# Two layers of sparse attention, gated recurrence and pooling, with output projections

A Trainium2 kernel in Tile, and a series of changes to it. Each change is traced through the code, then its result is given.

Each layer normalises and transposes 592 token rows (meta, prompt and sample) into `xh`/`xl`, and projects them with weights that `prefetch` loads through `nc.sync` and splits into high and low parts. `index` keeps the best keys of a query tile by repeated `max` and `match_replace`; `attend` then forms the softmax, transposes it and multiplies it by the values in the one `psv` bank, with a prompt tile's last 16 keys added by `rest`. A recurrence (`lru`), a pooling branch and the attention are gated, mixed and projected back onto the rows. `Side` queues emit steps of `lru`, `index` and `attend` between projections, in proportion to the time passed to `spend`. The framework gives tiles their slots and derives every semaphore from reads and writes in code order.

## The inputs

The reference program's inputs, by name, type and shape:

~~~text
x_prompt: float32 [1, 512, 1024]
x_sample: float32 [1, 64, 1024]
cache_k: float32 [2, 1, 256, 8, 64]
cache_v: float32 [2, 1, 256, 8, 64]
cache_kidx: float32 [2, 1, 256, 64]
state_conv: float32 [2, 1, 3, 512]
state_lru: float32 [2, 1, 512]
state_pool: float32 [2, 1, 15, 512]
meta_tokens: float32 [16, 1024]
norm_g: float32 [2, 1024]
w_in: float32 [2, 1024, 7492]
conv_w: float32 [2, 4, 512]
conv_b: float32 [2, 512]
lru_wa: float32 [2, 8, 64, 64]
lru_ba: float32 [2, 512]
lru_wx: float32 [2, 8, 64, 64]
lru_bx: float32 [2, 512]
lru_lambda: float32 [2, 512]
pool_w: float32 [2, 4, 128, 128]
pool_scale: float32 [2, 512]
w_branch_out: float32 [2, 3, 512, 1024]
w_out: float32 [2, 1024, 1024]
final_norm_g: float32 [1024]
~~~

## The kernel

This version passes the check below.

~~~python
from contextlib import ExitStack
import numpy as np
import concourse.bacc as bacc
import concourse.bass as bass
import concourse.tile as tile
from concourse import mybir
from concourse.bass_utils import run_bass_kernel_spmd
F32 = mybir.dt.float32
F32R = mybir.dt.float32r
BF16 = mybir.dt.bfloat16
AF = mybir.ActivationFunctionType
ALU = mybir.AluOpType
L = 2
D = 1024
NM = 16
SEQ = 512
NP = NM + SEQ
NS = 64
NT = NP + NS
PAST = 256
NH = 8
EPS = 1e-6
MASKED = -3.0e38
TAKEN = -3.3e38
SWAP = [i ^ 8 if i < 16 else i for i in range(32)]
TILES = [(0, 128), (128, 128), (256, 128), (384, 128), (512, 80)]
NPRM = 112
O_CW, O_CB, O_BA, O_BX, O_LAM, O_PS, O_H0, O_CS, O_PH = 0, 16, 20, 24, 28, 32, 36, 40, 52
LOOK_DMA = 6
LOOK_SPLIT = 3
NRAW = 3
NSPL = 3
RATE_LRU = 0.4
RATE_ATT = 0.43
class Side:
    def __init__(self, rate):
        self.rate = rate
        self.queues = []
        self.credit = 0.0
    def add(self, gen):
        self.queues.append(gen)
    def spend(self, ns):
        self.credit = self.credit + ns * self.rate if self.queues else 0.0
        while self.credit > 0 and self.queues:
            self.step()
    def step(self):
        try:
            self.credit -= next(self.queues[0])
        except StopIteration:
            self.queues.pop(0)
    def drain(self):
        while self.queues:
            self.step()
def build(ctx, tc, ap):
    nc = tc.nc
    pool = lambda name, bufs, **kw: ctx.enter_context(tc.tile_pool(name=name, bufs=bufs, **kw))
    const = pool("const", 1)
    lay = pool("lay", 1)
    xp = pool("xp", 1)
    big = pool("big", 3)
    yp = pool("yp", 1)
    wraw = pool("wraw", NRAW)
    wspl = pool("wspl", NSPL)
    tmp = pool("tmp", 1)
    ep = pool("ep", 3)
    sm = pool("sm", 6)
    lp = pool("lp", 2)
    psa = pool("psa", 3, space=bass.MemoryType.PSUM)
    psq = pool("psq", 2, space=bass.MemoryType.PSUM)
    psm = pool("psm", 2, space=bass.MemoryType.PSUM)
    psv = pool("psv", 1, space=bass.MemoryType.PSUM)
    dram = pool("dram", 1, space=bass.MemoryType.DRAM)
    ident = const.tile([128, 128], F32)
    rope_c = const.tile([128, NT], F32)
    rope_s = const.tile([128, NT], F32)
    rcnt = const.tile([128, 4, 15], F32)
    prm = const.tile([128, L, NPRM], F32)
    mhalf = const.tile([128, 1], F32)
    nc.gpsimd.memset(mhalf, -0.5)
    vrem = const.tile([128, 4, 4, 128], F32)
    nc.gpsimd.memset(vrem, 0.0)
    qiz = const.tile([128, 4, 128], F32)
    nc.gpsimd.memset(qiz, 0.0)
    hb = const.tile([128, L, 8], F32)
    psh = const.tile([128, L, 4], F32)
    sp = const.tile([128, 2, L, 4], F32)
    def setup_params():
        nc.vector.tensor_scalar(hb, prm[:, :, O_BA:O_BA + 8], 0.5, None, op0=ALU.mult)
        nc.vector.tensor_scalar(psh, prm[:, :, O_PS:O_PS + 4], 0.5, None, op0=ALU.mult)
        lam = prm[:, :, O_LAM:O_LAM + 4]
        t = [const.tile([128, L, 4], F32, name=f"spt{i}") for i in range(6)]
        nc.vector.scalar_tensor_tensor(t[0], lam, -1.0, lam, op0=ALU.mult, op1=ALU.max)
        nc.scalar.activation(t[1], t[0], AF.Exp, scale=-1.0)
        nc.vector.tensor_scalar(t[2], t[1], 2.0, None, op0=ALU.add)
        nc.vector.reciprocal(t[2], t[2])
        nc.vector.tensor_mul(t[2], t[2], t[1])
        nc.vector.tensor_mul(t[3], t[2], t[2])
        nc.vector.tensor_scalar(t[4], t[3], 1.0 / 17, 1.0 / 15, op0=ALU.mult, op1=ALU.add)
        for n in (13, 11, 9, 7, 5, 3, 1):
            nc.vector.tensor_mul(t[4], t[4], t[3])
            nc.vector.tensor_scalar(t[4], t[4], 1.0 / n, None, op0=ALU.add)
        nc.vector.scalar_tensor_tensor(t[4], t[4], 2.0, t[2], op0=ALU.mult, op1=ALU.mult)
        nc.vector.tensor_scalar(t[5], lam, -1.0, 0.0, op0=ALU.mult, op1=ALU.max)
        nc.vector.tensor_add(t[4], t[4], t[5])
        nc.vector.tensor_scalar(sp[:, 0], t[4], 4.0, None, op0=ALU.mult)
        nc.vector.tensor_scalar(sp[:, 1], t[4], -4.0, None, op0=ALU.mult)
    side = Side(RATE_ATT)
    side_lru = Side(RATE_LRU)
    def spend(ns):
        side_lru.spend(ns)
        side.spend(ns)
    slots = []
    for l in range(L):
        def tchunk(src, ks):
            out = []
            for a, b in ks:
                out.append((src[:, a:b, :], (b - a) * src.shape[2]))
            return out
        s_v = [tchunk(ap["wv"][l], [(0, 4), (4, 8)]), tchunk(ap["wvk"][l], [(0, 3), (3, 6), (6, 8)])]
        s_c = [[(ap["wc"][l, i], 1024)] for i in range(54)]
        s_b = [[[(ap["wb"][l, b, i], 1024)] for i in range(4)] for b in range(3)]
        s_o = [tchunk(ap["wo"][l, i], [(0, 4), (4, 8)]) for i in range(4)]
        slots.append(dict(v=s_v, c=s_c, b=s_b, o=s_o))
    C_QI, C_K, C_Q, C_XB, C_GB, C_XC, C_GC, C_GA, C_GM = 0, 2, 6, 10, 14, 18, 22, 26, 30
    def chunk_order(l):
        s = slots[l]
        o = s["v"] + [s["c"][C_QI], s["c"][C_QI + 1]]
        o += [s["c"][C_XB + g] for g in range(4)]
        o += [s["c"][C_K + g] for g in range(4)] + [s["c"][C_Q + g] for g in range(4)]
        o += [s["c"][C_GB + g] for g in range(4)]
        for n, b in enumerate((1, 2, 0)):
            if n == 1:
                for g in range(4):
                    o += [s["c"][C_XC + g], s["c"][C_GC + g]]
            if n == 2:
                o += [s["c"][C_GA + g] for g in range(4)]
            for i in range(4):
                o += [s["c"][C_GM + 8 * b + 2 * i], s["c"][C_GM + 8 * b + 2 * i + 1], s["b"][b][i]]
        o += s["o"]
        return o
    flat = []
    first = {}
    for l in range(L):
        for ch in chunk_order(l):
            first[id(ch)] = len(flat)
            flat.extend(ch)
    w_raw, w_hi, w_lo = {}, {}, {}
    done = [0, 0]
    def prefetch(i):
        while done[0] < min(i + LOOK_DMA, len(flat)):
            n = done[0]
            src, size = flat[n]
            r = wraw.tile([128, 1024], F32, name="wr")
            v = r[:, :size]
            if len(src.shape) == 3:
                v = v.rearrange("p (k c) -> p k c", k=src.shape[1])
            nc.sync.dma_start(v, src)
            w_raw[n] = r
            done[0] += 1
        while done[1] < min(i + LOOK_SPLIT, len(flat)):
            n = done[1]
            r, size = w_raw.pop(n), flat[n][1]
            h = wspl.tile([128, 1024], F32R, name="wh")
            lo = wspl.tile([128, 1024], F32R, name="wl")
            nc.scalar.activation(h[:, :size], r[:, :size], AF.Copy)
            nc.vector.tensor_sub(lo[:, :size], r[:, :size], h[:, :size].bitcast(F32))
            w_hi[n], w_lo[n] = h, lo
            done[1] += 1
    def take(ch):
        i = first[id(ch)]
        prefetch(i + len(ch) - 1)
        return [(w_hi.pop(i + n), w_lo.pop(i + n), ch[n][1]) for n in range(len(ch))]
    XTAG = ["lpa", "lpa", "pt", "sc", "rel", "lxc", "lthr", "lthi", "la", "lT"]
    XPOOL = [lp, lp] + [tmp] * 8
    def x_tiles(pre):
        t = []
        for i in range(5):
            t.append([XPOOL[2 * i + h].tile([128, 512], F32, tag=XTAG[2 * i + h], name=f"x{pre}{i}{h}")
                      for h in range(2)])
        return t
    x1 = dram.tile([NT, D], F32, name="x1")
    gb_t = {}
    def load_g(i):
        g = lay.tile([128, D], F32, name="gB", tag="gb")
        src = ap["gall"]
        nc.sync.dma_start(g, src[i:i + 1, :].broadcast_to([128, D]))
        gb_t[i] = g
    def sumsq(x, rows, ss, col, a, b):
        h = a // 512
        junk = psq.tile([128, 512], F32, name="junk", tag="qk")
        nc.scalar.activation(junk[:rows, :b - a], x[h][:rows, a - 512 * h:b - 512 * h], AF.Square,
                             accum_out=ss[:rows, col:col + 1])
    def rstd_of(ss, n, rows):
        r = sm.tile([128, 2], F32, name="rstd")
        nc.vector.tensor_scalar(r[:rows, 0:1], ss[:rows, 0:1], 1.0 / D, EPS, op0=ALU.mult, op1=ALU.add)
        for i in range(1, n):
            nc.vector.scalar_tensor_tensor(r[:rows, 0:1], ss[:rows, i:i + 1], 1.0 / D, r[:rows, 0:1],
                                           op0=ALU.mult, op1=ALU.add)
        nc.gpsimd.tensor_tensor(r[:rows, 1:2], r[:rows, 0:1], mhalf[:rows], op=ALU.pow)
        return r[:rows, 1:2]
    def scale_g(x, rows, g):
        out = []
        for h in range(2):
            xs = ep.tile([128, 512], F32, name="xs", tag="e")
            nc.gpsimd.tensor_tensor(xs[:rows], x[h][:rows], g[:rows, h * 512:h * 512 + 512], op=ALU.mult)
            out.append(xs)
        return out
    def norm_T(x, rows, col, rstd, g, xh, xl, xg=None):
        for h in range(2):
            if xg:
                xs = xg[h]
                nc.vector.tensor_scalar(xs[:rows], xs[:rows], rstd, None, op0=ALU.mult)
            else:
                xs = ep.tile([128, 512], F32, name="xs", tag="e")
                nc.vector.scalar_tensor_tensor(xs[:rows], x[h][:rows], rstd, g[:rows, h * 512:h * 512 + 512],
                                               op0=ALU.mult, op1=ALU.mult)
            p = psm.tile([128, 4, 128], F32, name="pT", tag="ms")
            for k in range(4):
                nc.tensor.transpose(p[:, k, :rows], xs[:rows, k * 128:k * 128 + 128], ident[:rows, :rows])
            dh = xh[:, 4 * h:4 * h + 4, col:col + rows]
            nc.scalar.activation(dh, p[:, :, :rows], AF.Copy)
            nc.vector.tensor_sub(xl[:, 4 * h:4 * h + 4, col:col + rows], p[:, :, :rows], dh.bitcast(F32))
    def new_xn():
        return (xp.tile([128, 8, NT], F32R, name="xh"), xp.tile([128, 8, NT], F32R, name="xl"))
    def mm3(out, pairs):
        n = len(pairs)
        for i, (a, b) in enumerate(pairs):
            nc.tensor.matmul(out, lhsT=a, rhs=b, start=(i == 0), stop=(i == n - 1))
    def t_project(ch, cols, src, evac, tiles=TILES):
        w = take(ch)
        sh, sl = src
        for t, (c0, rows) in enumerate(tiles):
            p = psa.tile([128, 512], F32, name="acc", tag="acc")
            pairs = []
            k = 0
            for hi, lo, size in w:
                for kk in range(size // cols):
                    wh, wl = hi[:, kk * cols:(kk + 1) * cols], lo[:, kk * cols:(kk + 1) * cols]
                    a, b = sh[:, k, c0:c0 + rows], sl[:, k, c0:c0 + rows]
                    pairs += [(a, wh), (b, wh), (a, wl)]
                    k += 1
            mm3(p[:rows, :cols], pairs)
            evac(t, c0, rows, p)
            spend(24 * max(cols, 256) / 2.4)
    def c_project(ch, nk, src, pieces, evac, w=None, off=0, stride=128):
        if w is None:
            w = take(ch)
        hi, lo, _ = w[0]
        sh, sl = src
        for i, (c0, n) in enumerate(pieces):
            p = psa.tile([128, 512], F32, name="acc", tag="acc")
            pairs = []
            for k in range(nk):
                wh = hi[:, k * stride + off:k * stride + off + 128]
                wl = lo[:, k * stride + off:k * stride + off + 128]
                a, b = sh[:, k, c0:c0 + n], sl[:, k, c0:c0 + n]
                pairs += [(wh, a), (wh, b), (wl, a)]
            mm3(p[:, :n], pairs)
            evac(i, c0, n, p[:, :n])
            spend(3 * nk * n / 2.4)
    FULL = [(0, 296), (296, 296)]
    def layer(l, xn, x_src, last):
        xh, xl = xn
        s = slots[l]
        C0 = NM if last else 0
        half = (NT - C0) // 2
        PIECES = [(C0, half), (C0 + half, half)]
        NC = NT - C0
        QK_ = big.tile([128, 8 * NT + 256], F32, name="QK", tag="big")
        QK = QK_[:, :8 * NT].rearrange("p (t c) -> p t c", t=8)
        VE = 5 * 512 + 3 * NT
        VI = big.tile([128, VE + 768], F32, name="VI", tag="big")
        V = VI[:, :2560].rearrange("p (t c) -> p t c", t=5)
        QI = VI[:, 2560:VE].rearrange("p (t c) -> p t c", t=3)
        qz = [QK_[:, 8 * NT:].rearrange("p (t c) -> p t c", t=2),
              VI[:, VE:VE + 256].rearrange("p (t c) -> p t c", t=2)]
        qzs = VI[:, VE + 256:].rearrange("p (t c) -> p t c", t=4)
        CH = big.tile([128, 5208], F32, name="CH", tag="big")
        kc = CH[:, 0:1024].rearrange("p (t c) -> p t c", t=4)
        cv = CH[:, 1024:2048].rearrange("p (t c) -> p t c", t=2)
        kx = CH[:, 2048:2304]
        vs = CH[:, 2304:2816]
        XB = CH[:, 2816:2816 + 4 * 598].rearrange("p (g c) -> p g c", g=4)
        prl = prm[:, l]
        bd = lay.tile([128, 2, 4, 128], F32, name="bd", tag="gb")
        pw = lay.tile([128, 4, 128], F32, name="pw")
        def late_loads():
            if l == 0:
                nc.sync.dma_start(rope_s, ap["rope"][1])
                nc.sync.dma_start(rope_c, ap["rope"][0])
                nc.sync.dma_start(prm, ap["prm"])
                nc.sync.dma_start(rcnt, ap["rcnt"])
                setup_params()
            nc.sync.dma_start(kx, ap["cxT"][l])
            nc.gpsimd.memset(bd, 0.0)
            nc.sync.dma_start(bd[0:64, :, :, 0:64], ap["lruw"][l, 0:64])
            nc.sync.dma_start(bd[64:128, :, :, 64:128], ap["lruw"][l, 64:128])
            nc.sync.dma_start(kc, ap["ckT"][l])
            nc.sync.dma_start(cv, ap["cv"][l])
            nc.sync.dma_start(pw, ap["poolw"][l])
            nc.gpsimd.memset(qz[0], 0.0)
            nc.gpsimd.memset(VI[:, VE:], 0.0)
            nc.gpsimd.memset(vs[64:128], 0.0)
            nc.gpsimd.memset(XB[:, :, 0:3], 0.0)
            nc.gpsimd.tensor_copy(XB[:, :, 531:534], prl[:, O_CS:O_CS + 12].rearrange("p (g c) -> p g c", g=4))
        wq = lay.tile([128, 5, 4], F32, name="wq")
        def rope(x, c0):
            r = x.shape[0]
            t = ep.tile([128, NT], F32, name="rt", tag="e")
            nc.vector.stream_shuffle(t[:r, c0:], x[:, c0:], SWAP)
            nc.gpsimd.tensor_tensor(t[:r, c0:], t[:r, c0:], rope_s[:r, c0:], op=ALU.mult)
            nc.gpsimd.tensor_tensor(x[:, c0:], x[:, c0:], rope_c[:r, c0:], op=ALU.mult)
            nc.vector.tensor_tensor(x[:, c0:], x[:, c0:], t[:r, c0:], op=ALU.add)
        def rotated(ch, dst, pieces):
            def ev(i, c0, n, p):
                nc.scalar.activation(dst[:, c0:c0 + n], p, AF.Copy)
            c_project(ch, 8, xn, pieces, ev)
            rope(dst, pieces[0][0])
        def indexer_keys():
            wt = ep.tile([4, NT], F32, name="wt", tag="e")
            wd = sm.tile([4, 128], F32, name="wd", bufs=1)
            def ev(t, c0, rows, p):
                ev_v(1)(t, c0, rows, p)
                st = sm.tile([128, 68], F32, name="kst", bufs=2)
                nc.scalar.activation(st[:rows], p[:rows, 256:324], AF.Copy)
                q = psm.tile([128, 4, 128], F32, name="pT", tag="ms")
                nc.tensor.transpose(q[:68, 0, :rows], st[:rows], ident[:rows, :rows])
                nc.scalar.activation(QI[0:64, 2, c0:c0 + rows], q[0:64, 0, :rows], AF.Copy)
                nc.scalar.activation(wt[:, c0:c0 + rows], q[64:68, 0, :rows], AF.Copy)
            t_project(s["v"][1], 324, xn, ev)
            rope(QI[0:64, 2], 0)
            nc.vector.tensor_copy(QI[64:128, 2], QI[0:64, 2])
            nc.sync.dma_start(ap["kx"][l], QI[0:64, 2])
            nc.gpsimd.tensor_copy(wd[:, 0:64], wt[:, NP:])
            nc.gpsimd.tensor_copy(wd[:, 64:128], wt[:, NP:])
            p = psm.tile([128, 4, 128], F32, name="pT", tag="ms")
            pw_ = p[:, 0, 0:20].rearrange("p (j h) -> p j h", j=5)
            for j in range(5):
                src = wd if j == 4 else wt[:, NM + 128 * j:NM + 128 * j + 128]
                nc.tensor.transpose(pw_[:, j], src, ident[0:4, 0:4])
            nc.scalar.activation(wq, pw_, AF.Copy)
        def out_rows(dst_p, dst_s, c0, rows, src):
            n = min(rows, NP - c0)
            nc.sync.dma_start(dst_p[c0:c0 + n], src[:n])
            if n < rows:
                nc.sync.dma_start(dst_s, src[n:rows])
        def ev_v(half_i):
            def f(t, c0, rows, p):
                a = slice(half_i * 256, half_i * 256 + 256)
                nc.scalar.activation(V[:rows, t, a], p[:rows, :256], AF.Copy)
                out_rows(ap["v_p"][l][:, a], ap["v_s"][l][:, a], c0, rows, V[:, t, a])
                if t == 4:
                    nc.sync.dma_start(vs[0:64, a], V[16:80, 4, a])
            return f
        bias = {}
        def kspan(j):
            w = NM + 128 * (j + 1)
            if w <= 512:
                return [(0, w)]
            return [(0, w // 2), (w // 2, w // 2)]
        def index(j):
            sample = j == 4
            rows = 128
            q0 = NP if sample else NM + 128 * j
            w = 320 if sample else NM + 128 * (j + 1)
            sc = tmp.tile([128, 528], F32, name="sc", tag="sc")
            spans = [(0, 320)] if sample else kspan(j)
            nq = 64 if sample else 128
            for par in range(2):
                o = 64 * par
                for z in range(0, 128, nq):
                    nc.gpsimd.tensor_copy(qiz[o:o + 64, par::2, z:z + nq], QI[o:o + 64, 0:2, q0:q0 + nq])
            for h in range(4):
                q = qiz[:, h]
                for a, n in spans:
                    p = psq.tile([128, 512], F32, name="pq", tag="qk")
                    if sample:
                        nc.tensor.matmul(p[:, 0:256], lhsT=q, rhs=kx, start=True, stop=True)
                        nc.tensor.matmul(p[:, 256:320], lhsT=q, rhs=QI[:, 2, NP:NT], start=True, stop=True)
                    else:
                        nc.tensor.matmul(p[:, :n], lhsT=q, rhs=QI[:, 2, a:a + n], start=True, stop=True)
                    wh = wq[:rows, j, h:h + 1]
                    if h == 0:
                        nc.vector.tensor_scalar(sc[:rows, a:a + n], p[:rows, :n], 0.0, wh, op0=ALU.max, op1=ALU.mult)
                    else:
                        r = tmp.tile([128, 400], F32, name="rel", tag="rel")
                        nc.scalar.activation(r[:rows, :n], p[:rows, :n], AF.Relu)
                        nc.vector.scalar_tensor_tensor(sc[:rows, a:a + n], r[:rows, :n], wh, sc[:rows, a:a + n],
                                                       op0=ALU.mult, op1=ALU.add)
                yield w * 1.1
            if not sample:
                nc.gpsimd.memset(sc[0:64, w - 64:w], MASKED)
            r0 = 64 if j == 0 else 0
            rr = slice(r0, rows)
            m8 = sm.tile([128, 8], F32, name="m8", bufs=2)
            for _ in range(10 if sample else 16):
                nc.vector.max(m8[rr], sc[rr, :w])
                nc.vector.match_replace(sc[rr, :w], m8[rr], sc[rr, :w], TAKEN)
                yield w * 2.1 + 140
            b = lp.tile([128, 528], BF16, name="bias", tag="bias")
            nc.vector.tensor_scalar(b[rr, :w], sc[rr, :w], TAKEN, -1.0e30, op0=ALU.not_equal, op1=ALU.mult)
            if j == 0:
                nc.vector.memset(b[0:64, 0:w - 64], 0.0)
                nc.vector.memset(b[0:64, w - 64:w], -1.0e30)
            bias[j] = b
            yield w
        def attend(j):
            sample = j == 4
            q0 = NP if sample else NM + 128 * j
            nq = 64 if sample else 128
            w = 320 if sample else NM + 128 * (j + 1)
            wm = w if sample else w - 16
            spans = [(0, 320)] if sample else kspan(j)
            b = bias.pop(j)
            nb = 3 if sample else j + 1
            if sample:
                for o in (0, 64):
                    nc.gpsimd.tensor_copy(qzs[o:o + 64, :, o:o + 64], QK[o:o + 64, 0:4, NP:NT])
            else:
                prem = lp.tile([128, NH, 16], F32, name="prem", tag="prem")
            pvs = {}
            P = {}
            def val(i, u):
                c = slice(u * 128, u * 128 + 128)
                if sample:
                    return cv[:, i, c] if i < 2 else vs[:, c]
                return V[:, i, c]
            def logits(units):
                T, M = {}, {}
                if not sample:
                    i = units[0] // 2
                    for o in (0, 64):
                        nc.gpsimd.tensor_copy(qz[i % 2][o:o + 64, o // 64], QK[o:o + 64, i, q0:q0 + 128])
                for u in units:
                    T[u] = lp.tile([128, 528], F32, name="lpa", tag="lpa")
                    M[u] = sm.tile([128, 4], F32, name="mn")
                for i, (a, n) in enumerate(spans):
                    ps = {}
                    for u in units:
                        p = ps[u] = psq.tile([128, 512], F32, name="pq", tag="qk")
                        if sample:
                            nc.tensor.matmul(p[:, 0:256], lhsT=qzs[:, u], rhs=kc[:, u, :], start=True, stop=True)
                            nc.tensor.matmul(p[:, 256:320], lhsT=qzs[:, u], rhs=QK[:, 4 + u, NP:NT],
                                             start=True, stop=True)
                        else:
                            nc.tensor.matmul(p[:, :n], lhsT=qz[u // 2 % 2][:, u % 2], rhs=QK[:, 4 + u // 2, a:a + n],
                                             start=True, stop=True)
                    for u in units:
                        t, mn = T[u], M[u]
                        nc.vector.tensor_tensor_reduce(t[:, a:a + n], ps[u][:, :n], b[:, a:a + n], -0.125,
                                                       3.0e38 if i == 0 else mn[:, i - 1:i], ALU.add, ALU.min,
                                                       mn[:, i:i + 1])
                i = len(spans) - 1
                for u in units:
                    t, mn = T[u], M[u]
                    nc.scalar.activation(t[:, :w], t[:, :w], AF.Exp, bias=mn[:, i:i + 1], scale=-1.0,
                                         accum_out=mn[:, 2:3])
                    nc.vector.reciprocal(mn[:, 3:4], mn[:, 2:3])
                    nc.gpsimd.tensor_scalar(t[:, :wm], t[:, :wm], mn[:, 3:4], None, op0=ALU.mult)
                    if sample:
                        nc.gpsimd.memset(t[:, w:384], 0.0)
                    else:
                        nc.gpsimd.tensor_scalar(prem[:, u], t[:, wm:w], mn[:, 3:4], None, op0=ALU.mult)
                    P[u] = t
            def values(units):
                i = units[0] if sample else units[0] // 2
                pt = tmp.tile([128, 4, 2, 128], F32, name="pt", tag="pt")
                for n, u in enumerate(units):
                    t = P.pop(u)
                    ps = psm.tile([128, 4, 128], F32, name="pT", tag="ms")
                    for k in range(nb):
                        nc.tensor.transpose(ps[:, k], t[:, 128 * k:128 * k + 128], ident)
                    if u % 2:
                        nc.vector.tensor_copy(pt[:, :nb, n], ps[:, :nb])
                    else:
                        nc.scalar.activation(pt[:, :nb, n], ps[:, :nb], AF.Copy)
                if sample:
                    if i == 0:
                        pvs[0] = psv.tile([128, 4, 128], F32, name="pv", tag="pv")
                    for k in range(nb):
                        nc.tensor.matmul(pvs[0][:, i], lhsT=val(k, i), rhs=pt[:, k, 0], start=(k == 0),
                                         stop=(k == nb - 1))
                    return
                if i % 2 == 0:
                    pvs[i // 2] = psv.tile([128, 2, 2, 128], F32, name="pv", tag="pv")
                for k in range(nb):
                    nc.tensor.matmul(pvs[i // 2][:, i % 2], lhsT=val(k, i), rhs=pt[:, k],
                                     start=(k == 0 and i % 2 == 0), stop=(k == nb - 1), skip_group_check=True)
            def half(a):
                for n in range(2):
                    o = 64 * n
                    nc.scalar.activation(QK[o:o + 64, 2 * a:2 * a + 2, q0:q0 + 128], pvs[a][o:o + 64, :, n], AF.Copy)
            def rest():
                ps = psm.tile([128, 4, 128], F32, name="pT", tag="ms")
                nc.tensor.transpose(ps[:, 0], prem.rearrange("p h c -> p (h c)"), ident)
                pr = tmp.tile([128, 128], F32, name="pr", tag="pr")
                nc.scalar.activation(pr, ps[:, 0], AF.Copy)
                p = psm.tile([128, 4, 128], F32, name="pT", tag="ms")
                for i in range(4):
                    nc.tensor.matmul(p[:, i], lhsT=vrem[:, j, i], rhs=pr, start=True, stop=True)
                a = QK[:, 0:4, q0:q0 + 128]
                nc.vector.tensor_tensor(a, p, a, op=ALU.add)
            if sample:
                for u in range(4):
                    logits([u])
                    yield w * 2.5
                    values([u])
                for o in (0, 64):
                    nc.scalar.activation(QK[o:o + 64, 0:4, NP:NT], pvs[0][o:o + 64, :, o:o + 64], AF.Copy)
            else:
                for u in range(4):
                    logits([2 * u, 2 * u + 1])
                    yield w * 2.5
                    values([2 * u, 2 * u + 1])
                    if u % 2:
                        half(u // 2)
                    yield w * 2.5
                rest()
            yield 300
        def attend_meta():
            n = NM
            mx = sm.tile([128, 3, NH], F32, name="mx", bufs=1)
            lm = sm.tile([128, NH, NM], F32, name="lm", bufs=1)
            bc = lambda a, m: a.rearrange("p (h o) -> p h o", o=1).to_broadcast([n, m, n])
            for s in range(2):
                p = psq.tile([128, 512], F32, name="pq", tag="qk")
                pr = p[:n, :4 * n].rearrange("p (h c) -> p h c", h=4)
                o = 64 * s
                for h in range(4):
                    nc.tensor.matmul(pr[:, h], lhsT=QK[o:o + 64, h, :n], rhs=QK[o:o + 64, 4 + h, :n],
                                     start=True, stop=True)
                nc.vector.tensor_reduce(mx[:n, 0, 4 * s:4 * s + 4], pr, axis=mybir.AxisListType.X, op=ALU.max)
                nc.vector.tensor_tensor(lm[:n, 4 * s:4 * s + 4], pr, bc(mx[:n, 0, 4 * s:4 * s + 4], 4),
                                        op=ALU.subtract)
            yield 1700
            nc.scalar.activation(lm[:n], lm[:n], AF.Exp, scale=0.125)
            nc.vector.tensor_reduce(mx[:n, 1], lm[:n], axis=mybir.AxisListType.X, op=ALU.add)
            nc.vector.reciprocal(mx[:n, 2], mx[:n, 1])
            nc.vector.tensor_tensor(lm[:n], lm[:n], bc(mx[:n, 2], NH), op=ALU.mult)
            yield 1000
            ps = psm.tile([128, 4, 128], F32, name="pT", tag="ms")
            pm = ps[:n, 0, :].rearrange("p (h c) -> p h c", h=NH)
            for h in range(NH):
                nc.tensor.transpose(pm[:, h], lm[:n, h], ident[:n, :n])
            lt = sm.tile([128, NH, NM], F32, name="lt", bufs=1)
            nc.vector.tensor_copy(lt[:n], pm)
            pv = psv.tile([128, 4, 128], F32, name="pv", tag="pv")
            for h in range(NH):
                o = 64 * (h % 2)
                nc.tensor.matmul(pv[o:o + 64, h // 2, :n], lhsT=V[:n, 0, h * 64:h * 64 + 64],
                                 rhs=lt[:n, 4 * (h % 2) + h // 2], start=True, stop=True)
            nc.scalar.activation(QK[:, 0:4, 0:n], pv[:, :, :n], AF.Copy)
            yield 2000
        stl = lay.tile([128, 4, 8], F32, name="stl")
        stp = lay.tile([128, 4, 30], F32, name="stp")
        def ev_pad(dst, pad):
            def f(i, c0, n, p):
                a = min(n, NP - c0)
                nc.scalar.activation(dst[:, pad + c0:pad + c0 + a], p[:, :a], AF.Copy)
                if a < n:
                    o = 2 * pad + c0 + a
                    nc.scalar.activation(dst[:, o:o + n - a], p[:, a:n], AF.Copy)
            return f
        def lru(g):
            xb = XB[:, g]
            n = 595
            xc = tmp.tile([128, 622], F32, name="lxc", tag="lxc")
            cw = lambda j: prl[:, O_CW + 4 * j + g:O_CW + 4 * j + g + 1]
            nc.vector.tensor_scalar(xc[:, :n], xb[:, 0:n], cw(0), prl[:, O_CB + g:O_CB + g + 1],
                                    op0=ALU.mult, op1=ALU.add)
            yield 400
            for j in range(1, 4):
                nc.vector.scalar_tensor_tensor(xc[:, :n], xb[:, j:j + n], cw(j), xc[:, :n],
                                               op0=ALU.mult, op1=ALU.add)
                yield 690
            nc.gpsimd.tensor_copy(stl[:, g, 0:3], xb[:, 528:531])
            nc.gpsimd.tensor_copy(stl[:, g, 4:7], xb[:, 595:598])
            th = []
            for w in range(2):
                t = tmp.tile([128, 622], F32, name=("lthr", "lthi")[w], tag=("lthr", "lthi")[w])
                for a, m in ((0, 298), (298, 297)):
                    p = psm.tile([128, 512], F32, name="pg", tag="ms")
                    nc.tensor.matmul(p[:, :m], lhsT=bd[:, w, g], rhs=xc[:, a:a + m], start=True, stop=True)
                    nc.scalar.activation(t[:, a:a + m], p[:, :m], AF.Tanh, scale=0.5,
                                         bias=hb[:, l, 4 * w + g:4 * w + g + 1])
                th.append(t[:, :n])
                yield 700
            tr, ti = th
            la = tmp.tile([128, 622], F32, name="la", tag="la")[:, :n]
            lT = tmp.tile([128, 622], F32, name="lT", tag="lT")[:, :n]
            s4, n4 = sp[:, 0, l, g:g + 1], sp[:, 1, l, g:g + 1]
            nc.scalar.activation(la, tr, AF.Exp, scale=n4, bias=n4)
            nc.scalar.activation(lT, tr, AF.Tanh, scale=s4, bias=s4)
            nc.scalar.activation(tr, la, AF.Square)
            nc.vector.scalar_tensor_tensor(ti, ti, 1.0, xc[:, :n], op0=ALU.add, op1=ALU.mult)
            nc.vector.scalar_tensor_tensor(lT, tr, 1.0, lT, op0=ALU.add, op1=ALU.mult)
            yield 1400
            nc.scalar.activation(lT, lT, AF.Sqrt)
            nc.vector.scalar_tensor_tensor(lT, lT, 0.5, ti, op0=ALU.mult, op1=ALU.mult)
            yield 700
            nc.vector.tensor_tensor_scan(xb[:, 0:NP], la[:, 0:NP], lT[:, 0:NP], 0.0, ALU.mult, ALU.add)
            nc.vector.tensor_tensor_scan(xb[:, 531:595], la[:, 531:595], lT[:, 531:595],
                                         prl[:, O_H0 + g:O_H0 + g + 1], ALU.mult, ALU.add)
            nc.gpsimd.tensor_copy(stl[:, g, 3:4], xb[:, 527:528])
            nc.gpsimd.tensor_copy(stl[:, g, 7:8], xb[:, 594:595])
            yield 1300
            if g == 3:
                nc.sync.dma_start(ap["st_l"][l], stl)
        def last_values():
            for h in range(NH):
                c = 64 * (h % 2)
                nc.sync.dma_start(vrem[16 * h:16 * h + 16, :, h // 2, c:c + 64], V[0:16, 1:5, h * 64:h * 64 + 64])
        def new_y():
            return (yp.tile([128, 4, NT], F32R, name="yh"), yp.tile([128, 4, NT], F32R, name="yl"))
        def gate(ch):
            e = ep.tile([128, NT], F32, name="e", tag="e")
            def ev(i, c0, n, p):
                nc.scalar.activation(e[:, c0:c0 + n], p, AF.Tanh, scale=0.5)
                nc.vector.scalar_tensor_tensor(e[:, c0:c0 + n], e[:, c0:c0 + n], 1.0, p, op0=ALU.add, op1=ALU.mult)
            c_project(ch, 8, (xh, xl), PIECES, ev)
            return e
        def split_y(y, g, e):
            yh, yl = y
            nc.scalar.activation(yh[:, g, C0:], e[:, C0:], AF.Copy)
            nc.vector.tensor_sub(yl[:, g, C0:], e[:, C0:], yh[:, g, C0:].bitcast(F32))
        state = {}
        def mix(b, n, y):
            if n == 0:
                state["m"] = big.tile([128, 8, NT], F32, name="m", tag="big")
            if n == 2:
                state["mh"] = big.tile([128, 8, NT], F32R, name="mh", tag="big")
                state["ml"] = big.tile([128, 8, NT], F32R, name="ml", tag="big")
            m = state["m"]
            for i in range(4):
                es = []
                for j in (2 * i, 2 * i + 1):
                    e = ep.tile([128, NT], F32, name="e", tag="e")
                    def ev(_, c0, nn, p, e=e):
                        nc.scalar.activation(e[:, c0:c0 + nn], p, AF.Tanh, scale=0.5)
                    c_project(s["c"][C_GM + 8 * b + j], 8, (xh, xl), PIECES, ev)
                    es.append(e)
                w = take(s["b"][b][i])
                for jj in range(2):
                    j, e = 2 * i + jj, es[jj]
                    dst = m[:, j] if n == 0 else e
                    def ev(_, c0, nn, p, e=e, dst=dst):
                        nc.vector.scalar_tensor_tensor(dst[:, c0:c0 + nn], e[:, c0:c0 + nn], 1.0, p,
                                                       op0=ALU.add, op1=ALU.mult)
                    c_project(None, 4, y, PIECES, ev, w=w, off=128 * jj, stride=256)
                    if n == 1:
                        nc.gpsimd.tensor_tensor(m[:, j, C0:], m[:, j, C0:], e[:, C0:], op=ALU.add)
                    if n == 2:
                        nc.gpsimd.tensor_tensor(e[:, C0:], m[:, j, C0:], e[:, C0:], op=ALU.add)
                        mh, ml = state["mh"], state["ml"]
                        nc.scalar.activation(mh[:, j, C0:], e[:, C0:], AF.Copy, scale=0.5)
                        nc.vector.scalar_tensor_tensor(ml[:, j, C0:], e[:, C0:], 0.5, mh[:, j, C0:].bitcast(F32),
                                                       op0=ALU.mult, op1=ALU.subtract)
        def pool_group(g, xq, e, y):
            w = 2 << g
            tags = ("la", "lT")
            cur, lo = xq, 0
            for i in range(g + 1):
                d = 1 << i
                nxt = tmp.tile([128, 622], F32, name=tags[i % 2], tag=tags[i % 2])
                nc.vector.tensor_add(nxt[:, lo + d:622], cur[:, lo + d:622], cur[:, lo:622 - d])
                cur, lo = nxt, lo + d
            pl = tmp.tile([128, 622], F32, name="lthr", tag="lthr")
            nc.vector.scalar_tensor_tensor(pl[:, w - 1:NP], cur[:, 15 + w - 1:15 + NP], 1.0 / w,
                                           xq[:, 15 + w - 1:15 + NP], op0=ALU.mult, op1=ALU.subtract)
            nc.vector.scalar_tensor_tensor(pl[:, NP:NT], cur[:, 558:622], 1.0 / w, xq[:, 558:622],
                                           op0=ALU.mult, op1=ALU.subtract)
            nc.vector.tensor_mul(pl[:, 0:w - 1], cur[:, 15:15 + w - 1], rcnt[:, g, 0:w - 1])
            nc.vector.tensor_sub(pl[:, 0:w - 1], pl[:, 0:w - 1], xq[:, 15:15 + w - 1])
            nc.gpsimd.tensor_copy(stp[:, g, 0:15], xq[:, 528:543])
            nc.gpsimd.tensor_copy(stp[:, g, 15:30], xq[:, 607:622])
            for c0, n in PIECES:
                p = psm.tile([128, 512], F32, name="pg", tag="ms")
                nc.tensor.matmul(p[:, :n], lhsT=pw[:, g], rhs=pl[:, c0:c0 + n], start=True, stop=True)
                nc.vector.scalar_tensor_tensor(e[:, c0:c0 + n], p[:, :n], psh[:, l, g:g + 1], e[:, c0:c0 + n],
                                               op0=ALU.mult, op1=ALU.mult)
            split_y(y, g, e)
            if g == 3:
                nc.sync.dma_start(ap["st_p"][l], stp)
        t_project(s["v"][0], 256, xn, ev_v(0))
        late_loads()
        indexer_keys()
        last_values()
        for i in range(2):
            rotated(s["c"][C_QI + i], QI[:, i], FULL)
        side.add(index(4))
        side.add(index(0))
        side.add(index(1))
        for g in range(4):
            c_project(s["c"][C_XB + g], 8, xn, FULL, ev_pad(XB[:, g], 3))
            side_lru.add(lru(g))
        for i in range(4):
            rotated(s["c"][C_K + i], QK[:, 4 + i], FULL)
        nc.sync.dma_start(ap["kT"][l], QK[:, 4:8])
        for i in range(4):
            rotated(s["c"][C_Q + i], QK[:, i], PIECES)
        side_lru.drain()
        if not last:
            side.add(attend_meta())
        side.add(attend(4))
        side.add(attend(0))
        side.add(index(2))
        side.add(attend(1))
        side.add(index(3))
        side.add(attend(2))
        side.add(attend(3))
        y = new_y()
        for g in range(4):
            e = gate(s["c"][C_GB + g])
            hg = XB[:, g]
            nc.vector.scalar_tensor_tensor(e[:, C0:NP], hg[:, C0:NP], 0.5, e[:, C0:NP], op0=ALU.mult, op1=ALU.mult)
            nc.vector.scalar_tensor_tensor(e[:, NP:NT], hg[:, 531:595], 0.5, e[:, NP:NT], op0=ALU.mult, op1=ALU.mult)
            split_y(y, g, e)
        mix(1, 0, y)
        y = new_y()
        for g in range(4):
            xq = tmp.tile([128, 622], F32, name="lxc", tag="lxc")
            nc.gpsimd.memset(xq[:, 0:15], 0.0)
            nc.gpsimd.tensor_copy(xq[:, 543:558], prl[:, O_PH + 15 * g:O_PH + 15 * g + 15])
            c_project(s["c"][C_XC + g], 8, xn, FULL, ev_pad(xq, 15))
            e = gate(s["c"][C_GC + g])
            pool_group(g, xq, e, y)
        mix(2, 1, y)
        side.drain()
        y = new_y()
        for g in range(4):
            e = gate(s["c"][C_GA + g])
            nc.vector.scalar_tensor_tensor(QK[:, g, C0:], QK[:, g, C0:], 0.5, e[:, C0:], op0=ALU.mult, op1=ALU.mult)
            split_y(y, g, QK[:, g])
        otiles = [(C0 + 128 * i, 128) for i in range(4)] + [(C0 + 512, NT - C0 - 512)]
        x = x_tiles("o")
        for t, (c0, rows) in enumerate(otiles):
            for h in range(2):
                nc.sync.dma_start(x[t][h][:rows], x_src[c0:c0 + rows, h * 512:h * 512 + 512])
        mix(0, 2, y)
        load_g(l + 1)
        g = gb_t[l + 1]
        ss = [sm.tile([128, 3], F32, name=f"ss{t}", bufs=1) for t in range(5)]
        nxt = None if last else new_xn()
        def ev_out(c):
            def f(t, c0, rows, p):
                xa = x[t][c // 2][:rows, 256 * (c % 2):256 * (c % 2) + 256]
                nc.vector.tensor_tensor(xa, p[:rows, :256], xa, op=ALU.add)
                if c == 1:
                    sumsq(x[t], rows, ss[t], 0, 0, 512)
                    if last:
                        a = x[t][0][:rows]
                        nc.gpsimd.tensor_tensor(a, a, g[:rows, 0:512], op=ALU.mult)
                if c >= 2:
                    sumsq(x[t], rows, ss[t], c - 1, 256 * c, 256 * c + 256)
                if c == 3:
                    r = rstd_of(ss[t], 3, rows)
                    if not last:
                        for h in range(2):
                            nc.sync.dma_start(x1[c0:c0 + rows, h * 512:h * 512 + 512], x[t][h][:rows])
                        norm_T(x[t], rows, c0, r, g, *nxt)
                    else:
                        dst = ap["y_p"][128 * t:128 * t + rows] if t < 4 else ap["y_s"]
                        a, b = x[t][0][:rows], x[t][1][:rows]
                        nc.vector.scalar_tensor_tensor(b, b, r, g[:rows, 512:1024], op0=ALU.mult, op1=ALU.mult)
                        nc.sync.dma_start(dst[:, 512:1024], b)
                        nc.scalar.activation(a, a, AF.Copy, scale=r)
                        nc.sync.dma_start(dst[:, 0:512], a)
            return f
        for c in range(4):
            t_project(s["o"][c], 256, (state["mh"], state["ml"]), ev_out(c), tiles=otiles)
        return nxt
    x = x_tiles("i")
    xn = new_xn()
    def load_x(t):
        c0, rows = TILES[t]
        for h in range(2):
            nc.sync.dma_start(x[t][h][:rows], ap["xin"][c0:c0 + rows, h * 512:h * 512 + 512])
    nc.sync.dma_start(ident, ap["ident"])
    load_x(0)
    load_g(0)
    load_x(1)
    prefetch(-5)
    prefetch(-4)
    for t in range(2, 5):
        load_x(t)
    for t, (c0, rows) in enumerate(TILES):
        ss = sm.tile([128, 3], F32, name=f"ss{t}", bufs=1)
        for h in range(2):
            sumsq(x[t], rows, ss, h, 512 * h, 512 * h + 512)
        norm_T(x[t], rows, c0, rstd_of(ss, 2, rows), gb_t[0], *xn, xg=scale_g(x[t], rows, gb_t[0]) if t else None)
    xn = layer(0, xn, ap["xin"], False)
    layer(1, xn, x1, True)
def tables():
    inv = np.float32(500000.0) ** (-np.arange(0, 16, 2, dtype=np.float32) / np.float32(16))
    pos = np.concatenate([np.arange(NP), PAST + np.arange(NS)]).astype(np.float32)
    ang = pos[:, None] * inv[None, :]
    c, s = np.cos(ang), np.sin(ang)
    rope = np.zeros((2, 128, NT), np.float32)
    rope[0] = 1.0
    for o in (0, 64):
        rope[0, o:o + 8] = rope[0, o + 8:o + 16] = c.T
        rope[1, o:o + 8] = -s.T
        rope[1, o + 8:o + 16] = s.T
    n = np.arange(15, dtype=np.float32)
    rc = np.stack([1.0 / np.minimum(w, n + 1) for w in (2.0, 4.0, 8.0, 16.0)]).astype(np.float32)
    return dict(ident=np.eye(128, dtype=np.float32), rope=rope, rcnt=np.broadcast_to(rc, (128, 4, 15)))
def layout(i):
    a = {k: np.asarray(v) for k, v in i.items()}
    cat = np.concatenate
    d = dict(tables())
    d["xin"] = cat([a["meta_tokens"], a["x_prompt"][0], a["x_sample"][0]])
    d["gall"] = cat([a["norm_g"], a["final_norm_g"][None]])
    w = a["w_in"].reshape(L, 8, 128, -1).transpose(0, 2, 1, 3)
    def cols(lo, n, size):
        return w[..., lo:lo + n * size].reshape(L, 128, 8, n, size).transpose(0, 3, 1, 2, 4)
    d["wv"] = w[..., 1024:1280]
    d["wvk"] = cat([w[..., 1280:1536], w[..., 2304:2372]], axis=3)
    d["wc"] = cat([cols(2048, 2, 128), cols(512, 4, 128), cols(0, 4, 128), cols(2372, 4, 128), cols(2884, 4, 128), cols(3396, 4, 128), cols(3908, 4, 128),
                   cols(1536, 4, 128), cols(4420, 24, 128)], axis=1).reshape(L, 54, 128, 1024)
    d["wb"] = a["w_branch_out"].reshape(L, 3, 4, 128, 4, 256).transpose(0, 1, 4, 3, 2, 5).reshape(L, 3, 4, 128, 1024)
    d["wo"] = a["w_out"].reshape(L, 8, 128, 4, 256).transpose(0, 3, 2, 1, 4)
    ch = lambda x: x.reshape(L, 4, 128).transpose(0, 2, 1)
    rows = lambda x: x.reshape(L, -1, 4, 128).transpose(0, 3, 2, 1).reshape(L, 128, -1)
    d["prm"] = cat([a["conv_w"].reshape(L, 4, 4, 128).transpose(0, 3, 1, 2).reshape(L, 128, 16),
                    ch(a["conv_b"]), ch(a["lru_ba"]), ch(a["lru_bx"]), ch(a["lru_lambda"]), ch(a["pool_scale"]),
                    ch(a["state_lru"][:, 0]), rows(a["state_conv"][:, 0]), rows(a["state_pool"][:, 0])],
                   axis=2).transpose(1, 0, 2)
    lw = np.stack([a["lru_wa"], a["lru_wx"]], axis=1)
    d["lruw"] = lw.reshape(L, 2, 4, 2, 64, 64).transpose(0, 3, 4, 1, 2, 5).reshape(L, 128, 2, 4, 64)
    d["poolw"] = a["pool_w"].transpose(0, 2, 1, 3)
    d["ckT"] = a["cache_k"][:, 0].reshape(L, PAST, 4, 128).transpose(0, 3, 2, 1)
    d["cv"] = a["cache_v"][:, 0].reshape(L, 2, 128, 512).transpose(0, 2, 1, 3)
    cx = a["cache_kidx"][:, 0].transpose(0, 2, 1)
    d["cxT"] = cat([cx, cx], axis=1)
    return {k: np.ascontiguousarray(v) for k, v in d.items()}
OUTS = dict(y_p=(SEQ, D), y_s=(NS, D), v_p=(L, NP, 512), v_s=(L, NS, 512), kT=(L, 128, 4, NT), kx=(L, 64, NT),
            st_l=(L, 128, 4, 8), st_p=(L, 128, 4, 30))
def kernel(**inputs):
    arrays = layout(inputs)
    nc = bacc.Bacc("TRN2", target_bir_lowering=False, num_devices=1, dynamic_dma_scratch_size=1024)
    ap = {}
    for k, v in arrays.items():
        ap[k] = nc.dram_tensor(k, v.shape, mybir.dt.from_np(v.dtype), kind="ExternalInput").ap()
    for k, s in OUTS.items():
        ap[k] = nc.dram_tensor(k, s, F32, kind="ExternalOutput").ap()
    with tile.TileContext(nc, schedule_with_timeline_sim=True) as tc:
        with ExitStack() as ctx:
            build(ctx, tc, ap)
    r = run_bass_kernel_spmd(nc, [arrays], core_ids=[0]).results[0]
    o = {k: np.asarray(r[k]) for k in OUTS}
    hd = lambda x: x.reshape(L, 1, -1, NH, 64)
    k = o["kT"].reshape(L, 2, 64, 4, NT).transpose(0, 4, 3, 1, 2).reshape(L, 1, NT, NH, 64)
    kx = o["kx"].transpose(0, 2, 1).reshape(L, 1, NT, 64)
    sl = o["st_l"].transpose(0, 3, 2, 1).reshape(L, 1, 8, 512)
    st = o["st_p"].transpose(0, 3, 2, 1).reshape(L, 1, 30, 512)
    got = (o["y_p"][None], o["y_s"][None], k[:, :, :NP], hd(o["v_p"]), kx[:, :, :NP], sl[:, :, 0:3], sl[:, :, 3],
           st[:, :, 0:15], k[:, :, NP:], hd(o["v_s"]), kx[:, :, NP:], sl[:, :, 4:7], sl[:, :, 7], st[:, :, 15:30])
    return tuple(np.ascontiguousarray(x) for x in got)
~~~

## The check

Each version is built for the chip and then run in the instruction-level simulator with its race detector on. The run must end, and the outputs must be finite and agree with the reference within bounds. A version can fail by a data race (a PSUM bank conflict among them), a semaphore race, a deadlock, NaN or inf, wrong values, a read of memory that it has not written, or a refusal by the build. The simulator fills memory that was never written with NaN and refuses most reads of bytes that still belong to an earlier tile. Tile gives a tile its slot at its first write; tiles of one tag take their slots in the order in which the code first writes them, while other ready work may be reordered; a deadlock over slots is found when the kernel is built.

## Change 1, to the kernel above

~~~diff
--- before.py
+++ after.py
@@ -77,7 +77,9 @@
     prm = const.tile([128, L, NPRM], F32)
     mhalf = const.tile([128, 1], F32)
     nc.gpsimd.memset(mhalf, -0.5)
-    vrem = const.tile([128, 4, 4, 128], F32)
+    prem = const.tile([128, 2, 4, 32], F32)
+    nc.gpsimd.memset(prem, 0.0)
+    vrem = const.tile([128, 4, 128], F32)
     nc.gpsimd.memset(vrem, 0.0)
     qiz = const.tile([128, 4, 128], F32)
     nc.gpsimd.memset(qiz, 0.0)
@@ -417,7 +419,10 @@
                 for o in (0, 64):
                     nc.gpsimd.tensor_copy(qzs[o:o + 64, :, o:o + 64], QK[o:o + 64, 0:4, NP:NT])
             else:
-                prem = lp.tile([128, NH, 16], F32, name="prem", tag="prem")
+                for h in range(NH):
+                    z = 32 * (h % 4)
+                    nc.vector.tensor_copy(vrem[z:z + 16, h // 2, 64 * (h % 2):64 * (h % 2) + 64],
+                                          V[0:16, j + 1, h * 64:h * 64 + 64])
             pvs = {}
             P = {}
             def val(i, u):
@@ -460,7 +465,8 @@
                     if sample:
                         nc.gpsimd.memset(t[:, w:384], 0.0)
                     else:
-                        nc.gpsimd.tensor_scalar(prem[:, u], t[:, wm:w], mn[:, 3:4], None, op0=ALU.mult)
+                        nc.gpsimd.tensor_scalar(prem[:, u // 4, u % 4, 0:16], t[:, wm:w], mn[:, 3:4], None,
+                                                op0=ALU.mult)
                     P[u] = t
             def values(units):
                 i = units[0] if sample else units[0] // 2
@@ -485,21 +491,20 @@
                     pvs[i // 2] = psv.tile([128, 2, 2, 128], F32, name="pv", tag="pv")
                 for k in range(nb):
                     nc.tensor.matmul(pvs[i // 2][:, i % 2], lhsT=val(k, i), rhs=pt[:, k],
-                                     start=(k == 0 and i % 2 == 0), stop=(k == nb - 1), skip_group_check=True)
-            def half(a):
+                                     start=(k == 0 and i % 2 == 0), stop=False, skip_group_check=True)
+            def rest(a):
+                ps = psm.tile([128, 4, 128], F32, name="pT", tag="ms")
+                nc.tensor.transpose(ps[:, 0], prem[:, a].rearrange("p h c -> p (h c)"), ident)
+                pr = tmp.tile([128, 128], F32, name="pr", tag="pr")
+                nc.scalar.activation(pr, ps[:, 0], AF.Copy)
+                pv = pvs[a]
+                for i in range(2):
+                    for n in range(2):
+                        nc.tensor.matmul(pv[:, i, n], lhsT=vrem[:, 2 * a + i], rhs=pr, start=False, stop=True,
+                                         skip_group_check=True)
                 for n in range(2):
                     o = 64 * n
-                    nc.scalar.activation(QK[o:o + 64, 2 * a:2 * a + 2, q0:q0 + 128], pvs[a][o:o + 64, :, n], AF.Copy)
-            def rest():
-                ps = psm.tile([128, 4, 128], F32, name="pT", tag="ms")
-                nc.tensor.transpose(ps[:, 0], prem.rearrange("p h c -> p (h c)"), ident)
-                pr = tmp.tile([128, 128], F32, name="pr", tag="pr")
-                nc.scalar.activation(pr, ps[:, 0], AF.Copy)
-                p = psm.tile([128, 4, 128], F32, name="pT", tag="ms")
-                for i in range(4):
-                    nc.tensor.matmul(p[:, i], lhsT=vrem[:, j, i], rhs=pr, start=True, stop=True)
-                a = QK[:, 0:4, q0:q0 + 128]
-                nc.vector.tensor_tensor(a, p, a, op=ALU.add)
+                    nc.scalar.activation(QK[o:o + 64, 2 * a:2 * a + 2, q0:q0 + 128], pv[o:o + 64, :, n], AF.Copy)
             if sample:
                 for u in range(4):
                     logits([u])
@@ -513,9 +518,8 @@
                     yield w * 2.5
                     values([2 * u, 2 * u + 1])
                     if u % 2:
-                        half(u // 2)
+                        rest(u // 2)
                     yield w * 2.5
-                rest()
             yield 300
         def attend_meta():
             n = NM
@@ -606,10 +610,6 @@
             yield 1300
             if g == 3:
                 nc.sync.dma_start(ap["st_l"][l], stl)
-        def last_values():
-            for h in range(NH):
-                c = 64 * (h % 2)
-                nc.sync.dma_start(vrem[16 * h:16 * h + 16, :, h // 2, c:c + 64], V[0:16, 1:5, h * 64:h * 64 + 64])
         def new_y():
             return (yp.tile([128, 4, NT], F32R, name="yh"), yp.tile([128, 4, NT], F32R, name="yl"))
         def gate(ch):
@@ -684,7 +684,6 @@
         t_project(s["v"][0], 256, xn, ev_v(0))
         late_loads()
         indexer_keys()
-        last_values()
         for i in range(2):
             rotated(s["c"][C_QI + i], QI[:, i], FULL)
         side.add(index(4))
@@ -837,7 +836,7 @@
             st_l=(L, 128, 4, 8), st_p=(L, 128, 4, 30))
 def kernel(**inputs):
     arrays = layout(inputs)
-    nc = bacc.Bacc("TRN2", target_bir_lowering=False, num_devices=1, dynamic_dma_scratch_size=1024)
+    nc = bacc.Bacc("TRN2", target_bir_lowering=False, num_devices=1)
     ap = {}
     for k, v in arrays.items():
         ap[k] = nc.dram_tensor(k, v.shape, mybir.dt.from_np(v.dtype), kind="ExternalInput").ap()
~~~

The remainder of 16 keys moves from a separate matmul and add into the `pvs` accumulation, with `vrem` refilled per `attend(j)`, `prem` made constant, and the scratch argument dropped. Two things are to be checked: whether all tile pools fit in SBUF beside the default DMA scratch, and whether `rest(a)`'s `start=False` matmuls add matching 32-row head blocks of `vrem` and `prem` onto finished `values` sums.

Per partition, with tiles padded to 32 bytes, `vrem` as `[128, 4, 128]` takes 2048 bytes and the constant `prem` 1024, so `const` holds 11904. `lp` keeps two slots of `bias` (1056) and of `lpa` (2112), 6336 in all. With `big` 62496, `xp` 37888, `wspl` 24576, `tmp` 21248, `yp` 18944, `wraw` 12288, `ep` 7104, `lay` 6848 and `sm` 2816 the sum is 212448. The Trainium skill's page "SBUF — State Buffer" takes 16 KiB of 224 for the scratch, leaving about 212,800 bytes, so the pools fit.

In a `pv` bank, `start=(k == 0 and i % 2 == 0)` clears the bits once; the odd pair overwrites cleared columns. All 512 columns are therefore written when `rest(a)` runs under `if u % 2:`. Its transpose goes to a `psm` bank, so `start=False` adds.

Head `h` occupies 16 rows from `32 * (h % 4)` in both `pr` and `vrem`; the other rows stay zero from the memsets. `V[0:16, j + 1]` is keys `wm` to `w`. Refills for the next `j` follow these reads in code order, and tracked dependencies keep them behind.

Verdict: it passes the check.

Result: the version passed the check.

## Change 2, to the kernel above

~~~diff
--- before.py
+++ after.py
@@ -31,7 +31,10 @@
 NRAW = 3
 NSPL = 3
 RATE_LRU = 0.4
-RATE_ATT = 0.43
+RATE_ATT = 0.53
+RATE_EARLY = 0.2
+def dve(cols, ops):
+    return cols / 0.96 + 150 * ops
 class Side:
     def __init__(self, rate):
         self.rate = rate
@@ -71,6 +74,8 @@
     psv = pool("psv", 1, space=bass.MemoryType.PSUM)
     dram = pool("dram", 1, space=bass.MemoryType.DRAM)
     ident = const.tile([128, 128], F32)
+    ones = const.tile([1, 128], F32)
+    nc.gpsimd.memset(ones, 1.0)
     rope_c = const.tile([128, NT], F32)
     rope_s = const.tile([128, NT], F32)
     rcnt = const.tile([128, 4, 15], F32)
~~~

The change raises `RATE_ATT` to 0.53, defines `RATE_EARLY` and `dve` without using them, and adds a constant `ones` tile filled by a memset. Two things are to be checked: whether the new interleaving of `side` work leaves every first write to the `bias`, `lpa`, `pv` and `big` tags a slot that can be freed, and whether `const` with `ones` still fits in SBUF.

`side` runs one queue front to back, so the rate moves only the `spend` call at which a step is emitted. From a layer's first `side.add` until `side.drain()`, that queue alone writes `bias`, `lpa` and `pv`, in a fixed order. `index(4)` and `index(0)` fill the two `bias` slots; the write in `index(1)` waits for the reads in `attend(4)` and holds only `sc`, next written by `index(2)` behind `attend(0)`. `attend(4)` needs neither, and ready work passes a waiting write, so the wait ends. `values` consumes each `lpa` pair, and `half` empties one `pv` before the next is written. Tiles of `qk` and `ms`, which other code shares, are read out before the next `yield` or `spend`.

In `big`, `m` takes the slot of `CH`, last read by `attend(4)` and the four `C_GB` gates. `index(4)`, `index(0)` and `index(1)` cost 30552, and the twelve projections between their `side.add` and the gates grant over 37000, so they are emitted by then. `attend_meta` and `attend(4)` cost 4700 + 3500 = 8200; the gates grant 4 × 5920 × 0.53 = 12550. In the last layer they grant 12211, and `attend(4)` alone costs 3500. Every read of `CH` thus precedes `mix(1, 0, y)`, and `mh` and `ml` come after the drain.

`ones` reserves 512 bytes on each partition. The pools then take 219104 of the 228352 left beside a 1024-byte scratch, so `const` and all later pools fit.

Verdict: it passes the check.

Result: the version passed the check.

## Change 3, to the kernel above

~~~diff
--- before.py
+++ after.py
@@ -837,7 +837,7 @@
             st_l=(L, 128, 4, 8), st_p=(L, 128, 4, 30))
 def kernel(**inputs):
     arrays = layout(inputs)
-    nc = bacc.Bacc("TRN2", target_bir_lowering=False, num_devices=1, dynamic_dma_scratch_size=1024)
+    nc = bacc.Bacc("TRN2", target_bir_lowering=False, num_devices=1)
     ap = {}
     for k, v in arrays.items():
         ap[k] = nc.dram_tensor(k, v.shape, mybir.dt.from_np(v.dtype), kind="ExternalInput").ap()
~~~

The change drops `dynamic_dma_scratch_size=1024` from the `bacc.Bacc` call, so the scratch takes its default size. Two things are to be checked: whether the SBUF pools, with `big`, `xp`, `wspl` and `tmp` the largest, fit in what the default scratch leaves of each partition, and whether the kernel's DMAs, issued through `nc.sync`, are correct whatever the scratch size.

The SBUF pools are opened in the order `const`, `lay`, `xp`, `big`, `yp`, `wraw`, `wspl`, `tmp`, `ep`, `sm`, `lp`. Per partition, with tiles padded to 32 bytes, the first ten take 17024, 6848, 37888, 3 × 20832 = 62496, 18944, 12288, 24576, 21248, 7104 and 2816 bytes, which is 211232. In `const`, `vrem` alone is 4 × 4 × 128 × 4 = 8192.

The Trainium skill's page "SBUF — State Buffer" gives 224 KiB per partition less a 16 KiB descriptor scratch, which is 212992 bytes. After `sm`, at most 1760 bytes remain. `lp` has two slots for each of three tags: `bias` 1056, `lpa` 2112 and `prem` 512, so it asks for 2 × 3680 = 7360. That is more than four times the space left, and `lp` cannot be placed.

Every transfer is a `nc.sync.dma_start`, whose descriptors are generated in hardware and never enter the scratch, so the DMAs are correct at either size. The fault is space alone: the build stops at `lp` before any instruction runs.

Verdict: the build refuses it.

Result: the version was refused by the build.

~~~text
ValueError: Not enough space for pool "lp" with 7.1875 kb per partition, max_allocated=0 in MemoryType.SB. There was 1.5625 kb per partition left
  Pool allocated at kernel.py:56
  line 847, in kernel: with ExitStack() as ctx:
~~~
